# A change to a kernel

A Trainium2 kernel in raw Bass. Each change is traced through the code before it is run; then its result is given, and at the end why.

## The inputs

From the reference program:

~~~python
D_MODEL = 1024
BATCH = 1
SEQ = 512
DEPTH = 1
HEAD_DIM = 64
D_MIX = D_MODEL
D_CONV = D_MIX // 2
D_ATTN = D_MIX - D_CONV
N_HEADS = D_ATTN // HEAD_DIM
CONV_WIDTH = 3
DILATED_BRANCHES = ((128, 1), (512, 4), (2048, 16))
BLOCK = 128
D_FF = ((-(-8 * D_MODEL // 3) + 255) // 256) * 256
D_IN = 3 * D_CONV + 3 * D_ATTN
EPS = 1e-6
SSM_WIDTH = D_MODEL // 2
SSM_GROUP = 16
SSM_GROUPS = SSM_WIDTH // SSM_GROUP
SSM_STATE = 64
SSM_CHUNK_MAX = 512
DT_MIN = 1e-3
DT_MAX = 1e-1
ATTN_HEADS = 8
ATTN_WIDTH = ATTN_HEADS * HEAD_DIM
IDX_HEADS = 8
IDX_DIM = 64
IDX_SCALE = (IDX_HEADS * IDX_DIM) ** -0.5
TOPK_MAX = 256
Q_BLOCK = 128
RMS_EPS = 1e-6
IN_WIDTHS = (
    SSM_WIDTH,
    SSM_WIDTH,
    ATTN_WIDTH,
    HEAD_DIM,
    HEAD_DIM,
    ATTN_WIDTH,
    IDX_HEADS * IDX_DIM,
    IDX_DIM,
    IDX_HEADS,
    D_MODEL,
    D_MODEL,
)
IN_COLS = sum(IN_WIDTHS)
IN_SPLITS = tuple(int(s) for s in np.cumsum(IN_WIDTHS)[:-1])
_drawn_inputs = setup_inputs
def setup_inputs(seed=0):
    out = dict(first_inputs(seed))
    for name, value in second_inputs(seed + 1).items():
        if name != "x":
            out[name + "_2"] = value
    return out
def setup_inputs(seed=0):
    import zlib
    import numpy as np
    out = dict(_drawn_inputs(seed))
    spreads = {}
    factors = {'norm_g_2': 8.0,
     'b_mod_2': 8.0,
     'a_re_2': 64.0,
     'a_im_2': 64.0,
     'b_re_2': 64.0,
     'b_im_2': 64.0,
     'c_re_2': 64.0,
     'c_im_2': 64.0,
     'log_dt_2': 64.0,
     'b_glu_2': 57.596}
    for name, (base, spread) in spreads.items():
        noise = np.random.default_rng([zlib.crc32(name.encode()), seed]).standard_normal(out[name].shape)
        drawn = base * np.exp(spread * noise) if base else spread * noise
        out[name] = __import__('jax').numpy.asarray(drawn.astype(out[name].dtype))
    for name, factor in factors.items():
        out[name] = (out[name] * factor).astype(out[name].dtype)
    return out
~~~

## The kernel

This version passes the check below. Parts that the changes do not touch are left out, as marked.

~~~python
import concourse.bass as bass
from concourse import mybir
from contextlib import ExitStack
import numpy as np
F32 = mybir.dt.float32
F32R = mybir.dt.float32r
I32 = mybir.dt.int32
ALU = mybir.AluOpType
ACT = mybir.ActivationFunctionType
AX = mybir.AxisListType
P = 128
S = 512
TB = S // P
D = 1024
KD = D // P
HALF = D // 2
KH = HALF // P
HD = 64
NPAIR = 4
# ... lines 20 to 26 left out
IDX_SCALE = float((8 * 64) ** -0.5)
G2, NST, GP = 32, 64, 16
NCH = G2 * NST // P
# ... lines 30 to 40 left out
N_IX = N_KV + 2
N_S5 = N_IX + 2 * NPAIR
# ... lines 43 to 47 left out
OFF = [0, 512, 896, 1152, 1280]
V_GMIX, V_CONV, V_GCONV, V_GATT, V_GFFN, V_C, V_NG, V_BMOD, V_BGLU, V_DSK, V_FG, V_GQ, V_GK = \
    0, 8, 20, 24, 28, 36, 44, 52, 76, 84, 88, 96, 97
NV1 = 98
W_ARE, W_AIM, W_LDT = 0, 16, 32
NV2 = 48
C_ID, C_DG, C_BD, C_M1, C_END = 0, 128, 256, 384, 896
# ... lines 55 to 65 left out
class Steps:
    def __init__(self, eng, sem):
        self.eng, self.sem, self.base, self.k, self.i, self.per = eng, sem, 0, 0, None, 0
    def mark(self, ins):
        ins.then_inc(self.sem, 1)
        self.k += 1
        return self.k
    def need(self, k=None):
        k = self.k if k is None else k
        self.eng.wait_ge(self.sem, self.base + k if self.i is None else self.i * self.per + (self.base + k))
# ... lines 76 to 80 left out
def program(nc, io):
    (x, g_mix, w_in, conv_w, g_q, g_k, g_conv_out, g_attn_out, w_out, g_ffn, w_gate, w_up, w_down,
     c_2, norm_g_2, w_mod_2, b_mod_2, w_in_2, a_re_2, a_im_2, b_re_2, b_im_2, c_re_2, c_im_2,
     d_skip_2, log_dt_2, w_glu_2, b_glu_2, w_a_o_2, w_b_o_2, w_out_2, final_g_2, consts) = io[:-1]
    out = io[-1]
    e_dram = nc.dram_tensor("rotations", [NCH, P, 2, S], F32, kind="Internal").ap()
    with ExitStack() as ctx:
        base = (nc.sbuf_base + 63) // 64 * 64
        top = [base]
        def at(name, shape, dt=F32, off=None):
            size = 4 * int(np.prod(shape[1:]))
            if off is None:
                off = top[0]
                top[0] += (size + 31) // 32 * 32
            return nc.alloc_sbuf_tensor_at(name, shape, dt, offset=off)
        def sem(name):
            return ctx.enter_context(nc.semaphore(name))
        PB = [ctx.enter_context(nc.psum_tensor(f"bank{b}", [P, S], F32)) for b in range(8)]
        SB, TBANK, OB = (PB[4], PB[5]), (PB[6], PB[2]), PB[7]
        xT = at("xT", [P, KD, S])
        hH, hL = at("hH", [P, KD, S], F32R), at("hL", [P, KD, S], F32R)
# ... lines 102 to 104 left out
        cst = at("cst", [P, C_M1])
        vec, svec = at("vec", [P, NV1]), at("svec", [P, NV2])
        ones = at("ones", [P, P])
        epst = at("epst", [P, 1])
        csil, mod, gs = at("csil", [P, KD]), at("mod", [P, 3 * KD]), at("gs", [P, KD])
        mx, nmx, rs, rinv = (at(n, [P, 8]) for n in ("mx", "nmx", "rs", "rinv"))
        sm = at("sm", [P, 24])
        sp = at("sp", [P, 20, NCH])
        spi = at("spi", [P, NCH], I32)
        hbg, ldt = at("hbg", [P, KH]), at("ldt", [P, 2])
        m8 = at("m8", [P, 3, 8])
# ... lines 116 to 122 stand in the diff
            at(n, [P, S], F32, A0 + 2048 * j) for j, n in enumerate(names))
        cuP = at("cuP", [P, S + 2], F32, A0 + 2048 * 13)
        mixH, mixL = at("mixH", [P, KD, S], F32R, A0 + 32768), at("mixL", [P, KD, S], F32R, A0 + 49152)
        macc = at("macc", [P, 3 * D], F32, A0 + 65536)
        mraw = [at(f"mraw{s}", [P, D], F32, A0 + 77824 + 4096 * s) for s in range(2)]
        ssc, ssa = at("ssc", [P, S], F32, A0 + 86016), at("ssa", [P, S], F32, A0 + 88064)
        rc, ra = at("rc", [P, S], F32, A0), at("ra", [P, S], F32, A0 + 2048)
        nt1, nt2 = at("nt1", [P, S], F32, A0 + 4096), at("nt2", [P, S], F32, A0 + 6144)
        wo1, wo2 = at("wo1", [P, S], F32, A0 + 8192), at("wo2", [P, S], F32, A0 + 10240)
# ... lines 132 to 152 left out
        r1, gt, ut, sg, a32, sqx = (at(n, [P, S], F32, B0 + 26624 + 2048 * j) for j, n in
# ... lines 154 to 164 left out
        kvraw, kiraw = at("kvraw", [P, S], F32, B0), at("kiraw", [P, S], F32, B0 + 2048)
        xaS = at("xaS", [P, S], F32, B0 + 20480)
        mask1 = at("mask1", [P, S], F32, B0 + 40960)
        pw = at("pw", [P, 2, LEVELS, NCH], F32, B0 + 43008)
# ... lines 169 to 176 stand in the diff
        gfree = [sem(f"gfree{s}") for s in range(2)]
# ... lines 178 to 186 stand in the diff
        tr_mm, t_free, pv, o_free, yo_rdy = (sem(n) for n in ("tr_mm", "t_free", "pv", "o_free", "yo_rdy"))
        ssum, ssm, rr, nt_done = (sem(n) for n in ("ssum", "ssm", "rr", "nt_done"))
        x1_rdy, x1h, x1l = sem("x1_rdy"), sem("x1h"), sem("x1l")
        sg_rdy, a32_rdy, ah_rdy, a_done, dn_done = (sem(n) for n in ("sg_rdy", "a32_rdy", "ah_rdy", "a_done", "dn_done"))
        mod_mm, pw_rdy, e_out = sem("mod_mm"), sem("pw_rdy"), sem("e_out")
        sq2_rdy, sq2_used, h2f, h2h, h2_done = (sem(n) for n in ("sq2_rdy", "sq2_used", "h2f", "h2h", "h2_done"))
        trig_a, trig_r = sem("trig_a"), sem("trig_r")
        kdup, bd_rdy, s5_tr, s5_ev, bb_rdy, rot_rdy = (
            sem(n) for n in ("kdup", "bd_rdy", "s5_tr", "s5_ev", "bb_rdy", "rot_rdy"))
        kv_tr, kv_ev, ix_ready, relu_rdy, r_used = (sem(n) for n in ("kv_tr", "kv_ev", "ix_ready", "relu_rdy", "r_used"))
        xa_rdy, bu_done, bu_free, h_rdy, y_mm, y_free, yg_rdy, ya_h, ya_done = (
            sem(n) for n in ("xa_rdy", "bu_done", "bu_free", "h_rdy", "y_mm", "y_free", "yg_rdy", "ya_h", "ya_done"))
        e_full = [sem(f"e_full{s}") for s in range(2)]
        e_used = sem("e_used")
        th_rdy, y2h, y2_done, ybh, yb_done = (
            sem(n) for n in ("th_rdy", "y2h", "y2_done", "ybh", "yb_done"))
        mg_rdy, mgh, mg_done = sem("mg_rdy"), sem("mgh"), sem("mg_done")
        x3_rdy, xf_rdy, xf_tr, ot_done, fin = (sem(n) for n in ("x3_rdy", "xf_rdy", "xf_tr", "ot_done", "fin"))
        def wait(eng, s, v):
            if not (isinstance(v, int) and v <= 0):
                eng.wait_ge(s, v)
        class Slot:
            def __init__(self, first, j=0, per=0, i=0):
                c = first + j
                self.par = c % 2
                self.n = c + per * i if isinstance(i, int) else i * per + c
                self.half = c // 2 + per // 2 * i if isinstance(i, int) else i * (per // 2) + c // 2
                self.gf = self.half - (KF // 2 if c >= N_KV else 0)
            def next(self, k=2):
                s = Slot(0)
                s.par, s.n, s.half, s.gf = self.par, self.n + k, self.half + k // 2, self.gf + k // 2
                return s
# ... lines 219 to 221 left out
            eng.wait_ge(gfree[s.par], s.gf + 1)
        def blk(t, k):
            return t[:, k * P:(k + 1) * P]
# ... lines 225 to 232 stand in the diff
                wait(sp_, lo_done, s.n - 1)
                dst = raw[s.par][:].rearrange("p (k c) -> p k c", k=shape)[:, :, 0:width]
                sp_.dma_start(dst, src).then_inc(w_full[s.par], 16)
# ... lines 236 to 273 left out
            def at_(i, last):
                s = Slot(N_AT + 1, 0, 2, i)
                wait(sp_, lo_done, s.n - 1)
                for e in range(2):
                    dst = raw[s.par][:].rearrange("p (k e c) -> p k e c", k=KH, e=2)[:, :, e, :]
                    src = w_glu_2[0].rearrange("(k p) c -> p k c", p=P)[:, :, bass.ds(i * P + e * HALF, P)]
                    sp_.dma_start(dst, src).then_inc(glu_full if e else w_full[s.par], 16)
# ... lines 281 to 285 left out
            with sp_.Fori(0, KD // 2) as i:
                load(Slot(N_AB, 0, 2, i), cols(w_a_o_2, i * (2 * P), 2 * P), 2 * P, KH)
                load(Slot(N_AB, 1, 2, i), cols(w_b_o_2, i * (2 * P), 2 * P), 2 * P, KH)
            with sp_.Fori(0, KD // 2) as i:
                for s in range(2):
                    load(Slot(N_O2, s, 2, i), cols(w_out_2, i * (2 * P) + s * P))
            for t in range(TB):
                sp_.wait_ge(fin, t + 1)
                sp_.dma_start(out[0, t * P:(t + 1) * P, :], out_tok[:, t, :]).then_inc(out_done, 16)
            sp_.wait_ge(out_done, 16 * TB)
# ... lines 296 to 317 stand in the diff
                    pool.dma_start(mraw[m % 2][:], w_mod_2[0][bass.ds(i * (2 * P) + (m // 3) * P, P),
                                                             (m % 3) * D:(m % 3 + 1) * D]).then_inc(m_full[m % 2], 16)
            pool.wait_ge(pw_rdy, 1)
            pool.wait_ge(pv, 2 * NPAIR)
            st = Steps(pool, pstep)
            with pool.Fori(0, NCH // 2) as i:
# ... lines 324 to 347 left out
            for e, (b, c) in enumerate(((b_re_2, c_re_2), (b_im_2, c_im_2))):
                pool.dma_start(braw[:, e], b[0].rearrange("(s g) n p -> (g n) s p", g=2)).then_inc(s5_in, 16)
                pool.dma_start(craw[:, e], c[0].rearrange("(k g) p n -> (g p) k n", g=8)).then_inc(s5_in, 16)
            pool.wait_ge(s5_ev, 2)
            pool.wait_ge(s5_cv, 1)
# ... lines 353 to 359 left out
            def rotations(c, i):
                pool.wait_ge(e_used, i * 4 + (c + 1))
                src = e_dram[bass.ds(i * 4 + c, 1)] if not isinstance(i, int) else e_dram[i * 4 + c:i * 4 + c + 1]
                pool.dma_start(ebuf[c % 2][:], src.rearrange("a p e t -> (a p) e t")).then_inc(e_full[c % 2], 16)
# ... lines 364 to 388 left out
        def _(pe):
            mm = nc.tensor.matmul
            def transposes(dst, srcs, idn=ident):
                for t, src in enumerate(srcs):
                    m, kk = src.shape[1], src.shape[0]
                    ins = nc.tensor.transpose(dst[0:m, t * P:t * P + kk], src, idn[0:kk, 0:kk])
                return ins
            def products(s, terms):
                pe.wait_ge(lo_done, s.n + 1)
                for k, rh, rl, o, a, z in terms:
                    mm(o, blk(wH[s.par], k), rh, start=a, stop=False)
                    mm(o, blk(wH[s.par], k), rl, start=False, stop=False)
                    ins = mm(o, blk(wL[s.par], k), rh, start=False, stop=z)
                ins.then_inc(slot_used, 1)
            def project(s, m=P, each=None):
                wait(pe, gfree[s.par], s.gf)
                pe.wait_ge(lo_done, s.n + 1)
                o = PB[s.par][0:m, :]
                for k in range(KD):
                    a, b = wH[s.par][:, k * P:k * P + m], wL[s.par][:, k * P:k * P + m]
                    if each is not None:
                        pe.wait_ge(each, k + 1)
                    mm(o, a, hH[:, k, :], start=(k == 0), stop=False)
                    mm(o, a, hL[:, k, :], start=False, stop=False)
                    ins = mm(o, b, hH[:, k, :], start=False, stop=(k == KD - 1))
                ins.then_inc(slot_used, 1)
# ... lines 415 to 424 left out
            def attend(a, v, vcol):
# ... lines 426 to 431 left out
                wait(pe, o_free, a + 1)
                for hh in range(2):
                    r = slice(HD * hh, HD * hh + HD)
                    pe.wait_ge(t_free, a * 8 + (4 * hh + 4 + 2))
                    for kb in range(TB):
                        ins = mm(OB[r, P * kb:S], v[:, kb, vcol(hh)], pT[:, hh, OFF[kb]:OFF[kb + 1]],
                                 start=(kb == 0), stop=(kb == TB - 1), skip_group_check=True)
                    ins.then_inc(pv, 1)
# ... lines 440 to 459 stand in the diff
                for e, sq in enumerate((sqq, sqk)):
                    mm(SB[e][:], bdones, sq[:], start=True, stop=True).then_inc(ss_mm, 1)
            def mix(i, last):
                for j in range(3):
                    project(Slot(3, j, 6, i))
                freed(pe, Slot(2, 0, 6, i))
                transposes(PB[3], [vT[:, blkc(b)] for b in range(TB)]).then_inc(vtr, 1)
# ... lines 467 to 469 left out
                if not last:
                    qkv(6, i)
                pe.wait_ge(vt_done, i + 1)
# ... lines 473 to 479 stand in the diff
                mix(i, False)
            mix(NPAIR - 1, True)
            pe.wait_ge(ssum, 1)
            mm(PB[4][:], ones[:], ssc[:], start=True, stop=True).then_inc(ssm, 1)
            pe.wait_ge(ssum, 2)
            mm(PB[5][:], ones[:], ssa[:], start=True, stop=True).then_inc(ssm, 1)
            for c in range(3 * KD):
                ins = mm(PB[6][:, c:c + 1], macc[:, blkc(c)], ones[:, 0:1], start=True, stop=True)
            ins.then_inc(mod_mm, 1)
# ... lines 489 to 496 left out
            mm(PB[4][:], ones[:], ss1[:], start=True, stop=True).then_inc(ssm, 1)
# ... lines 498 to 501 left out
            def down(i, first, last):
                for s in range(2):
# ... lines 504 to 510 left out
                    for d in (range(KD) if not first or s else (2, 3, 4, 5, 6, 7, 0, 1)):
# ... lines 512 to 516 left out
                        ins = mm(PB[d][:], blk(wL[s], d), rh, start=False, stop=z, skip_group_check=True)
                        if z and d < KD - 1:
                            ins.then_inc(dn_done, 1)
                    ins.then_inc(slot_used, 1)
# ... lines 521 to 524 left out
            for d in range(KD):
                pe.wait_ge(sq2_rdy, d + 1)
                mm(PB[0][:], ones[:], (sqx, a32)[d % 2][:], start=(d == 0), stop=(d == KD - 1),
                   skip_group_check=True).then_inc(sq2_used, 1)
# ... lines 529 to 557 left out
            def y_out(j, c):
# ... lines 559 to 562 left out
                for e, h in enumerate(((hr0, hr1)[c % 2], (hi0, hi1)[c % 2])):
                    ins = mm(OB[:], cpS[:, c, e, :], h[:], start=False, stop=(c == 3 and e == 1), skip_group_check=True)
                ins.then_inc(y_mm, 1)
            def s5(j, last):
                pe.wait_ge(bb_rdy, j + 1)
                pe.wait_ge(xa_rdy, j + 1)
                for c in range(4):
                    pe.wait_ge(bu_free, j * 4 + (c + 1))
                    r = slice(32 * c, 32 * c + 32)
                    for e in range(2):
                        ins = mm((SB if c % 2 == 0 else TBANK)[e][:], bbS[r, e, :], xaS[r, :], start=True, stop=True)
# ... lines 574 to 604 left out
            pe.wait_ge(y2_done, KH)
            pe.wait_ge(yb_done, KH)
# ... lines 607 to 612 left out
            def to_tokens(i):
                for s in range(2):
                    pe.wait_ge(xf_rdy, i * 2 + (s + 1))
                    wait(pe, ot_done, i * 2 + 1)
                    transposes(TBANK[s], [(t3, t4)[s][:, blkc(b)] for b in range(TB)]).then_inc(xf_tr, 1)
# ... lines 618 to 625 left out
            for t in range(TB):
                ins = mm(PB[4][:, t:t + 1], gr[:, blkc(t)], ones[:, 0:1], start=True, stop=True)
            ins.then_inc(ssm, 1)
        @block.scalar
        def _(act):
            A = nc.scalar.activation
            def copy(o, i_, scale=1.0):
                return A(o, i_, ACT.Copy, scale=scale)
            def split_hi(s):
                act.wait_ge(w_full[s.par], s.half * 16 + 16)
                wait(act, slot_used, s.n - 1)
                copy(wH[s.par][:], raw[s.par][:]).then_inc(hi_done, 1)
            def used(s):
                act.wait_ge(slot_used, s.n + 1)
            def rsqrt(o, ps, scale, k, done):
                act.wait_ge(ssm, k)
                A(o, ps, ACT.Ln, bias=epst[:, 0:1], scale=scale).then_inc(astep, 1)
                a_n[0] += 1
                act.wait_ge(astep, a_n[0])
                A(o, o, ACT.Exp, scale=-0.5).then_inc(done, 1)
            a_n = [0]
# ... lines 647 to 669 stand in the diff
            def qkv(first, i, a):
                s = [Slot(first, j, 6, i) for j in range(3)]
                wait(act, qn_rdy, a)
                wait(act, ss_mm, a * 2)
                for sl, dst, sq in ((s[0], qraw, sqq), (s[1], kraw, sqk)):
                    used(sl)
                    copy(dst[:], PB[sl.par][:])
                    A(sq[:], PB[sl.par][:], ACT.Square).then_inc(gfree[sl.par], 1)
                    split_hi(sl.next())
                used(s[2])
                wait(act, vtr, a)
                copy(vT[:], PB[s[2].par][:]).then_inc(gfree[s[2].par], 1)
            def head_rsqrt(a):
                for e, r in enumerate((rq, rk)):
                    act.wait_ge(ss_mm, a * 2 + (e + 1))
                    A(r[:], SB[e][:], ACT.Ln, bias=epst[:, 0:1], scale=1.0 / HD).then_inc(ss_rd, 1)
                    act.wait_ge(ss_rd, a * 2 + (e + 1))
                    A(r[:], r[:], ACT.Exp, scale=-0.5).then_inc(rs_rdy, 1)
            def softmax(a):
                for hh in range(2):
                    act.wait_ge(nm, a * 2 + (hh + 1))
                    for b in range(TB):
                        c = 4 * hh + b
                        l = L[:, hh, CB[b]:CB[b + 1]]
                        ins = A(l, l, ACT.Exp, bias=nmx[:, c:c + 1], accum_out=rs[:, c:c + 1])
                    ins.then_inc(ex, 1)
            def p_evac(a):
                for hh in range(2):
                    for kb in range(TB):
                        act.wait_ge(tr_mm, a * 8 + (4 * hh + kb + 1))
                        n = S - P * kb
                        copy(pT[:, hh, OFF[kb]:OFF[kb + 1]], TBANK[kb % 2][:, 0:n]).then_inc(t_free, 1)
            def mix(i, last):
# ... lines 703 to 705 left out
                if not (isinstance(i, int) and i == 0):
                    wait(act, ych, i + 1)
                copy(u_s[:], PB[u.par][:]).then_inc(gfree[u.par], 1)
# ... lines 709 to 715 left out
                A(dyn(mixH, i), yc[:], ACT.Identity, scale=vec[:, bass.ds(i + V_GCONV, 1)]).then_inc(ych, 1)
# ... lines 717 to 791 left out
            with act.Fori(0, NPAIR) as i:
# ... lines 793 to 798 left out
                for hh in range(2):
                    for b in range(1, TB):
# ... lines 801 to 803 left out
                        A(relu_b[u % 2][:, 0:P * (b + 1)], SB[u % 2][:, 0:P * (b + 1)], ACT.Relu,
                          scale=IDX_SCALE).then_inc(relu_rdy, 1)
# ... lines 806 to 866 left out
            with act.Fori(0, KD // 2) as i:
# ... lines 868 to 871 left out
                for e in range(2):
                    act.wait_ge(mg_rdy, i * 2 + (e + 1))
                    copy(dyn(hH, i * 2 + e), dyn(tga, i * 2 + e), 0.5).then_inc(mgh, 1)
            def out2(i, last):
                for s in range(2):
# ... lines 877 to 883 left out
                    A((t3, t4)[s][:], dyn(xT, d), ACT.Identity, scale=vec[:, bass.ds(d + V_FG, 1)]).then_inc(xf_rdy, 1)
# ... lines 885 to 888 left out
            A(sm[:, 12:16], PB[4][:, 0:4], ACT.Ln, bias=epst[:, 0:1], scale=1.0 / D).then_inc(astep, 1)
            a_n[0] += 1
            act.wait_ge(astep, a_n[0])
            A(sm[:, 16:20], sm[:, 12:16], ACT.Exp, scale=-0.5).then_inc(rr, 1)
        @block.vector
        def _(dve):
            v = nc.vector
            TT, TS, STT = v.tensor_tensor, v.tensor_scalar, v.scalar_tensor_tensor
            MU, AD, SU = ALU.mult, ALU.add, ALU.subtract
# ... lines 898 to 903 left out
            def split_lo(s):
                dve.wait_ge(hi_done, s.n + 1)
                TT(wL[s.par][:], raw[s.par][:], wH[s.par][:].bitcast(F32), SU).then_inc(lo_done, 1)
            def used(s):
                dve.wait_ge(slot_used, s.n + 1)
            def newton(r, ss, scale, ta, tb):
                mark(TS(ta, ss, scale, EPS, MU, AD))
                mark(TT(tb, r, r, MU))
                need()
                mark(TT(tb, tb, ta, MU))
                need()
                mark(TS(tb, tb, -0.5, 1.5, MU, AD))
                need()
                return mark(TT(r, r, tb, MU))
            for s, n in ((sc_free, 2), (m_used, 3), (r_used, 3), (bu_free, 2), (e_used, 2), (h_rdy, 1), (ot_done, 1), (ya_done, 1)):
                for _ in range(n):
# ... lines 920 to 955 stand in the diff
                for f in fs:
                    need()
                    mark(f())
            MAGIC, PI, TWO_PI = 12582912.0, 3.1415925, 6.283185307179586
            LN2H, LN2L = 0.693359375, -2.12194440e-4
            def exp(dst, src):
                z, n, r, p = par(8), par(9), par(10), par(11)
                seq(lambda: TS(z, src, -87.0, 88.0, ALU.max, ALU.min),
                    lambda: TS(n, z, 1.4426950408889634, MAGIC, MU, AD),
                    lambda: TS(n, n, MAGIC, None, SU),
                    lambda: STT(r, n, -LN2H, z, MU, AD),
                    lambda: STT(r, n, -LN2L, r, MU, AD),
                    lambda: TS(p, r, 1 / 5040, None, MU))
                for c in (1 / 720, 1 / 120, 1 / 24, 1 / 6, 1 / 2, 1.0):
                    seq(lambda: STT(p, p, c, r, AD, MU))
                seq(lambda: TS(n, n, 127.0, None, AD),
                    lambda: v.tensor_copy(spi[:], n),
                    lambda: TS(spi[:], spi[:], 23, None, ALU.logical_shift_left),
# ... lines 974 to 979 stand in the diff
            C3 = TWO_PI - C1 - C2
            th, n, r, t = par(2), par(9), par(4), par(10)
            seq(lambda: TT(th, aim, par(0), MU),
                lambda: TS(n, th, 1 / TWO_PI, MAGIC, MU, AD),
                lambda: TS(n, n, MAGIC, None, SU),
                lambda: STT(th, n, -C1, th, MU, AD),
                lambda: STT(th, n, -C2, th, MU, AD),
                lambda: STT(th, n, -C3, th, MU, AD),
                lambda: TS(r, th, PI, -PI, ALU.min, ALU.max),
                lambda: TS(par(5), th, TWO_PI / 4, None, AD),
                lambda: TS(t, par(5), PI, -TWO_PI, ALU.is_gt, MU),
                lambda: TT(par(5), par(5), t, AD),
# ... lines 992 to 997 stand in the diff
            seq(lambda: TT(nr, par(1), cs, MU),
                lambda: TS(nr, nr, -1.0, None, AD),
                lambda: TT(ni, par(1), sn, MU),
# ... lines 1001 to 1006 left out
                lambda: TT(crr, crr, t, AD),
                lambda: TT(crr, crr, rd, MU),
                lambda: TT(cri, ni, are, MU),
# ... lines 1010 to 1015 stand in the diff
                c, s = pw[:, 0, k, :], pw[:, 1, k, :]
                need()
                mark(TT(par(9), c, s, SU))
                mark(TT(par(10), c, s, AD))
                need()
                mark(STT(pw[:, 1, k + 1, :], c, 2.0, s, MU, MU))
# ... lines 1022 to 1024 left out
            def qk_norm(a):
# ... lines 1026 to 1028 left out
                STT(kn[:], kraw[:], vec[:, V_GK:V_GK + 1], rk[:], MU, MU).then_inc(qn_rdy, 1)
            def score_max(a, masks):
                for hh in range(2):
# ... lines 1032 to 1038 left out
                    TS(nmx[:, 4 * hh:4 * hh + 4], mx[:, 4 * hh:4 * hh + 4], -1.0, None, MU).then_inc(nm, 1)
            def normalise(a):
                for hh in range(2):
# ... lines 1042 to 1044 left out
                    for b in range(TB):
                        l = L[:, hh, CB[b]:CB[b + 1]]
                        ins = TS(l, l, rinv[:, 4 * hh + b:4 * hh + b + 1], None, MU)
                    ins.then_inc(pn, 1)
            def mod_rows(i, ms):
                for m in ms:
                    dve.wait_ge(m_full[m % 2], i * 48 + 16 * (m // 2 + 1))
                    wait(dve, m_used, i * 6 + m + 1)
                    o = macc[:, (m % 3) * D:(m % 3 + 1) * D]
                    STT(o, mraw[m % 2][:], col(csil, i * 2 + m // 3), o, MU, AD).then_inc(m_used, 1)
            def mix(i, last):
# ... lines 1056 to 1062 left out
                TS(cv[:], cuP[:, 2:S + 2], col(vec, i + (V_CONV + 8)), None, MU).then_inc(gfree[gc.par], 1)
# ... lines 1064 to 1070 left out
                wait(dve, ych, i + 1)
# ... lines 1072 to 1079 left out
                if not last:
                    split_lo(Slot(3, 3, 6, i).next())
                    mod_rows(i, range(2, 4))
                    split_lo(Slot(3, 4, 6, i).next())
                    mod_rows(i, range(4, 6))
                    split_lo(Slot(3, 5, 6, i).next())
                else:
                    mod_rows(i, range(2, 6))
# ... lines 1088 to 1096 stand in the diff
                mix(i, False)
                st.leave(NPAIR - 1)
            mix(NPAIR - 1, True)
            need()
            v.memset(ss1[:], 0.0).then_inc(ssum, 1)
            v.memset(nt1[:], 0.0).then_inc(ssum, 1)
            dve.wait_ge(mod_mm, 1)
# ... lines 1104 to 1112 stand in the diff
                for s in range(2):
                    sl, d = Slot(N_WO, s, 2, i), i * 2 + s
                    used(sl)
                    mark(TT(wo1[:], PB[s][:], rc[:], MU))
                    TT(wo2[:], PB[2 + s][:], ra[:], MU).then_inc(gfree[s], 1)
                    need()
                    mark(TT(dyn(xT, d), dyn(xT, d), wo1[:], AD))
                    freed(dve, sl)
                    need()
                    TT(dyn(xT, d), dyn(xT, d), wo2[:], AD).then_inc(x1_rdy, 1)
                    split_lo(sl.next())
                    dve.wait_ge(x1h, d + 1)
                    mark(TT(ss1[:], ss1[:], sqx[:], AD))
                    STT(dyn(hL, d), dyn(xT, d), col(vec, d + V_GFFN), dyn(hH, d).bitcast(F32), MU, SU).then_inc(x1l, 1)
                    need()
                    mark(v.memset(m8[:, 0, 0:1], 0.0))
# ... lines 1129 to 1135 stand in the diff
                g_, u_ = Slot(N_FF, 0, 2, i), Slot(N_FF, 1, 2, i)
                used(g_)
                TT(gt[:], PB[0][:], r1[:], MU).then_inc(gfree[0], 1)
                split_lo(g_.next())
                used(u_)
                TT(ut[:], PB[1][:], r1[:], MU).then_inc(gfree[1], 1)
                split_lo(u_.next())
                dve.wait_ge(sg_rdy, i + 1)
                freed(dve, u_)
                TT(a32[:], sg[:], ut[:], MU).then_inc(a32_rdy, 1)
                dve.wait_ge(ah_rdy, i + 1)
                TT(dyn(aL, i), a32[:], dyn(aH, i).bitcast(F32), SU).then_inc(a_done, 1)
                mark(v.memset(m8[:, 0, 0:1], 0.0))
                st.leave(KF)
            with dve.Fori(0, KF // 2) as i:
                for s in range(2):
                    split_lo(Slot(N_DN, s, 2, i).next())
            for d in range(KD):
                if d < KD - 1:
                    dve.wait_ge(dn_done, d + 1)
                else:
                    dve.wait_ge(slot_used, N_DN + KF)
# ... lines 1158 to 1164 stand in the diff
                STT(hL[:, d, :], (sg, a32)[d % 2][:], mod[:, d:d + 1], hH[:, d, :].bitcast(F32), AD, SU
                    ).then_inc(h2_done, 1)
            for d in range(KD):
                wait(dve, h2_done, d - 1)
                STT((sg, a32)[d % 2][:], xT[:, d, :], gs[:, d:d + 1], r1[:], MU, MU).then_inc(h2f, 1)
# ... lines 1170 to 1172 left out
            dve.wait_ge(s5_in, 64)
            dve.wait_ge(e_out, 16 * NCH)
# ... lines 1175 to 1182 left out
            for g2 in range(2):
                r = slice(HD * g2, HD * g2 + HD)
                mark(TT(bdg[r, 0, :, GP * g2:GP * g2 + GP], tb_[0][r], tb_[1][r], SU))
                ins = TT(bdg[r, 1, :, GP * g2:GP * g2 + GP], tb_[2][r], tb_[3][r], AD)
            ins.then_inc(bd_rdy, 1)
            for k, (raw_, dst) in enumerate(((kvraw, kn), (kiraw, k2))):
                freed(dve, Slot(N_KV, k))
                v.tensor_copy(dst[0:HD, :], raw_[0:HD, :])
                v.tensor_copy(dst[HD:P, :], raw_[0:HD, :]).then_inc(kdup, 1)
                split_lo(Slot(N_KV, k).next())
            for e in range(2):
                dve.wait_ge(s5_tr, 3 + e)
                for g2 in range(2):
                    src = PB[4 + e][0:HD, :].rearrange("n (s g q) -> n s g q", g=2, q=GP)[:, :, g2, :]
                    ins = TS(cTt[HD * g2:HD * g2 + HD, e, :, GP * g2:GP * g2 + GP], src, (1.0, -1.0)[e], None, MU)
            ins.then_inc(s5_cv, 1)
# ... lines 1199 to 1201 left out
            with dve.Fori(0, NPAIR) as i:
                q, z = Slot(N_IX, 0, 2, i), Slot(N_IX, 1, 2, i)
                split_lo(q.next())
                for hh in range(2):
                    for b in range(1, TB):
                        u = 3 * hh + b - 1
                        dve.wait_ge(relu_rdy, i * 6 + (u + 1 + 2))
                        wait(dve, r_used, i * 6 + u + 1)
# ... lines 1210 to 1223 left out
            def take8(m):
                need(m)
                settled(dve)
                for b in range(3):
                    w = work[:, CB[b + 1]:CB[b + 2]]
                    mark(v.match_replace(w, m8[:, b, :], w, GONE))
            def gelu_low(j):
                dve.wait_ge(ya_h, j + 1)
# ... lines 1232 to 1238 stand in the diff
                    dve.wait_ge(bu_done, q + 1)
                    dve.wait_ge(e_full[c % 2], j * 32 + 16 * (c // 2 + 1))
                    dve.wait_ge(h_rdy, q + 1)
# ... lines 1242 to 1256 left out
                    need(a)
                    TT(t1[:], gr[:], co, MU)
                    need()
# ... lines 1260 to 1268 stand in the diff
            with dve.Fori(1, KH - 1) as j:
                st.enter(j - 1, S5_STEPS)
                s5(j, False)
                st.leave(KH - 2)
            s5(KH - 1, True)
            gelu_low(KH - 1)
# ... lines 1275 to 1283 left out
            def att(i, last):
# ... lines 1285 to 1291 left out
                STT(dyn(sza, i), thg[:], 1.0, dyn(sza, i), AD, MU).then_inc(gfree[1], 1)
                dve.wait_ge(y2h, i + 1)
                STT(dyn(y2L, i), dyn(sza, i), 0.5, dyn(y2H, i).bitcast(F32), MU, SU).then_inc(y2_done, 1)
# ... lines 1295 to 1301 left out
                STT(dyn(ybL, i), dyn(szb, i), 1.0, dyn(ybH, i).bitcast(F32), MU, SU).then_inc(yb_done, 1)
# ... lines 1303 to 1307 left out
            with dve.Fori(0, KD // 2) as i:
                st.enter(i, 3)
                for s, tg in enumerate((tga, tgb)):
# ... lines 1311 to 1313 left out
                    STT(dyn(tg, i * 2 + 1), dyn(tg, i * 2 + 1), 1.0, PB[s + 2][:], AD, MU).then_inc(gfree[s], 1)
# ... lines 1315 to 1320 left out
                for e in range(2):
                    d = i * 2 + e
                    dve.wait_ge(mgh, d + 1)
                    STT(dyn(hL, d), dyn(tga, d), 0.5, dyn(hH, d).bitcast(F32), MU, SU).then_inc(mg_done, 1)
# ... lines 1325 to 1328 left out
            def residual(i, j, last=False):
                sl, d, s = Slot(N_O2, j, 2, i), i * 2 + j, j % 2
                used(sl)
                STT(dyn(xT, d), PB[s][:], col(mod, d + 2 * KD), dyn(xT, d), MU, AD).then_inc(x3_rdy, 1)
# ... lines 1333 to 1352 left out
                st.leave(KD // 2 - 2)
            residual(KD // 2 - 1, 0, True)
            tokens(KD // 2 - 2)
# ... lines 1356 to 1362 stand in the diff
                TS(out_tok[:, t, :], out_tok[:, t, :], sm[:, 16 + t:17 + t], None, MU).then_inc(fin, 1)
_INS = ["x", "g_mix", "w_in", "conv_w", "g_q", "g_k", "g_conv_out", "g_attn_out", "w_out", "g_ffn", "w_gate", "w_up",
        "w_down", "c_2", "norm_g_2", "w_mod_2", "b_mod_2", "w_in_2", "a_re_2", "a_im_2", "b_re_2", "b_im_2", "c_re_2",
        "c_im_2", "d_skip_2", "log_dt_2", "w_glu_2", "b_glu_2", "w_a_o_2", "w_b_o_2", "w_out_2", "final_g_2"]
# ... lines 1367 to 1379 left out
~~~

## The check

Each version is built for the chip and then run in the instruction-level simulator with its race detector on. The run must end, and the outputs must be finite and agree with the reference within bounds. A version can fail by a data race, a semaphore race, a deadlock, NaN or inf, wrong values, a read of memory that it has not written, or a refusal by the build. The simulator fills memory that was never written with NaN and refuses most reads of bytes that still belong to an earlier tile. The race detector takes semaphore waits and drains, with what follows from them, as order. Queue order serves between TensorE's matmuls and transposes, except in the row-tile case below; on another engine it does not order a compute instruction's write after an earlier compute instruction's read, whatever the distance. It also counts as data races, when nothing orders them, two engines on one PSUM bank and 32-partition quadrant, reads included; two matmuls from different row tiles of one tiling mode into one bank and quadrant; and two Pool instructions in which different Q7 cores both read or both write the same 16 partitions, the cores being counted from each operand's start partition. A wait on an engine's compute instruction covers its earlier compute instructions. Most reads of SBUF or PSUM bytes last written under another tensor's name are refused, padding included.

## Change 1, to the kernel above

~~~diff
--- before.py
+++ after.py
@@ -116,7 +116,7 @@
         ident, diag, bdones = cst[:, C_ID:C_DG], cst[:, C_DG:C_BD], cst[:, C_BD:C_M1]
         A0 = top[0]
         aH, aL = at("aH", [P, KF, S], F32R, A0), at("aL", [P, KF, S], F32R, A0 + 4 * KF * S)
-        x_tok, xn_tok = at("x_tok", [P, TB, D], F32, A0), at("xn_tok", [P, TB, D], F32, A0 + 16384)
+        x_tok = at("x_tok", [P, TB, D], F32, A0)
         row1, row2 = at("row1", [P, P], F32, A0 + 32768), at("row2", [P, P], F32, A0 + 33280)
         names = ["qraw", "kraw", "vT", "u_s", "sqq", "sqk", "rq", "rk", "cv", "yc", "sqc", "yo", "sqa"]
         (qraw, kraw, vT, u_s, sqq, sqk, rq, rk, cv, yc, sqc, yo, sqa) = (
@@ -169,8 +169,9 @@
         vt2 = at("vt2", [P, TB, HD], F32, B0 + 43008)
         wtok = at("wtok", [P, TB, 8], F32, B0 + 44032)
         assert B0 + 44160 <= nc.sbuf_usable_end
-        x_in, cst_in, mask_in, glu_full, vec_in, s5_in, out_done = (
-            sem(n) for n in ("x_in", "cst_in", "mask_in", "glu_full", "vec_in", "s5_in", "out_done"))
+        x_in = [sem(f"x_in{t}") for t in range(TB)]
+        cst_in, mask_in, glu_full, vec_in, vecp_in, svec_in, s5_in, out_done = (
+            sem(n) for n in ("cst_in", "mask_in", "glu_full", "vec_in", "vecp_in", "svec_in", "s5_in", "out_done"))
         w_full = [sem(f"w_full{s}") for s in range(2)]
         hi_done, lo_done = sem("hi_done"), sem("lo_done")
         slot_used = sem("slot_used")
@@ -178,9 +179,10 @@
         m_full = [sem(f"m_full{s}") for s in range(2)]
         m_used = sem("m_used")
         vstep, astep, pstep = sem("vstep"), sem("astep"), sem("pstep")
-        pe_pre, pre_done, init_v, init_a = (sem(n) for n in ("pe_pre", "pre_done", "init_v", "init_a"))
-        ss0, r0d, xn_done, hin_done, vec_rdy, s5_cv = (
-            sem(n) for n in ("ss0", "r0d", "xn_done", "hin_done", "vec_rdy", "s5_cv"))
+        pe_pre, vec_cp, init_v, init_p = (sem(n) for n in ("pe_pre", "vec_cp", "init_v", "init_p"))
+        r0d, xt_mm, xt_done, sq0_rdy, sq0_used, h1f, h1h, h1_done, vec_rdy, s5_cv = (
+            sem(n) for n in ("r0d", "xt_mm", "xt_done", "sq0_rdy", "sq0_used", "h1f", "h1h", "h1_done", "vec_rdy",
+                             "s5_cv"))
         ss_mm, ss_rd, rs_rdy, qn_rdy = (sem(n) for n in ("ss_mm", "ss_rd", "rs_rdy", "qn_rdy"))
         vtr, vt_done, ych = sem("vtr"), sem("vt_done"), sem("ych")
         sc_ready, sc_free, nm, ex, pn = (sem(n) for n in ("sc_ready", "sc_free", "nm", "ex", "pn"))
@@ -225,8 +227,9 @@
         block = ctx.enter_context(nc.Block())
         @block.sync
         def _(sp_):
+            sp_.dma_start(cst[:], consts[:, 0:C_M1]).then_inc(cst_in, 16)
             for t in range(TB):
-                sp_.dma_start(x_tok[:, t, :], x[0, t * P:(t + 1) * P, :]).then_inc(x_in, 16)
+                sp_.dma_start(x_tok[:, t, :], x[0, t * P:(t + 1) * P, :]).then_inc(x_in[t], 16)
             def cols(w, c, n=P):
                 return w[0].rearrange("(k p) c -> p k c", p=P)[:, :, bass.ds(c, n)]
             def load(s, src, width=P, shape=KD):
@@ -296,22 +299,16 @@
         @block.gpsimd
         def _(pool):
             g = nc.gpsimd
-            pool.dma_start(cst[:], consts[:, 0:C_M1]).then_inc(cst_in, 16)
-            pool.dma_start(mask1[:], consts[:, C_M1:C_END]).then_inc(mask_in, 16)
-            rows = [(g_mix, V_GMIX, 8), (g_conv_out, V_GCONV, 4), (g_attn_out, V_GATT, 4), (g_ffn, V_GFFN, 8),
-                    (c_2, V_C, 8), (norm_g_2, V_NG, 8), (b_mod_2, V_BMOD, 24), (b_glu_2, V_BGLU, 8),
-                    (d_skip_2, V_DSK, 4)]
-            for v, r, n in rows:
-                pool.dma_start(row1[r:r + n, :], v.rearrange("a (n p) -> (a n) p", p=P)).then_inc(vec_in, 16)
             pool.dma_start(row1[V_CONV:V_CONV + 12, :],
-                           conv_w.rearrange("a w (n p) -> (a w n) p", p=P)).then_inc(vec_in, 16)
-            pool.dma_start(row1[V_FG:V_FG + 8, :], final_g_2.rearrange("(n p) -> n p", p=P)).then_inc(vec_in, 16)
+                           conv_w.rearrange("a w (n p) -> (a w n) p", p=P)).then_inc(vecp_in, 16)
+            pool.dma_start(row1[V_FG:V_FG + 8, :], final_g_2.rearrange("(n p) -> n p", p=P)).then_inc(vecp_in, 16)
             for r, v in ((V_GQ, g_q), (V_GK, g_k)):
                 for e in range(2):
-                    pool.dma_start(row1[r:r + 1, e * HD:(e + 1) * HD], v).then_inc(vec_in, 16)
-            for r, v in ((W_ARE, a_re_2), (W_AIM, a_im_2)):
-                pool.dma_start(row2[r:r + NCH, :], v[0].rearrange("(s g) n -> s (g n)", g=2)).then_inc(vec_in, 16)
-            pool.dma_start(ldt[W_LDT:W_LDT + NCH, :], log_dt_2[0].rearrange("(s g) -> s g", g=2)).then_inc(vec_in, 16)
+                    pool.dma_start(row1[r:r + 1, e * HD:(e + 1) * HD], v).then_inc(vecp_in, 16)
+            pool.dma_start(mask1[:], consts[:, C_M1:C_END]).then_inc(mask_in, 16)
+            g.memset(macc[:], 0.0)
+            g.memset(ssc[:], 0.0)
+            g.memset(ssa[:], 0.0).then_inc(init_p, 1)
             with pool.Fori(0, NPAIR) as i:
                 for m in range(6):
                     pool.wait_ge(m_used, i * 6 + (m + 2))
@@ -440,20 +437,27 @@
             for s in (y_mm, y_mm, ix_ready, xf_tr):
                 pe.nop().then_inc(s, 1)
             pe.wait_ge(cst_in, 16)
-            pe.wait_ge(vec_in, 16 * 18)
+            pe.wait_ge(svec_in, 16 * 3)
             pe.wait_ge(r0d, 1)
-            nc.tensor.transpose(PB[6][:, 0:NV1], row1[0:NV1, :], ident[0:NV1, 0:NV1]).then_inc(pe_pre, 1)
             nc.tensor.transpose(PB[7][:, 0:NV2], row2[0:NV2, :], ident[0:NV2, 0:NV2]).then_inc(pe_pre, 1)
-            for f in range(2 * KD):
-                src = xn_tok if f < KD else x_tok
-                if f == 0:
-                    pe.wait_ge(xn_done, 1)
-                wait(pe, pre_done, f - 1)
-                transposes(PB[f % 2], [src[:, t, (f % KD) * P:(f % KD) * P + P] for t in range(TB)]).then_inc(pe_pre, 1)
-            pe.wait_ge(pre_done, 2 * KD)
-            def qkv(first, i):
+            for t in range(TB):
+                pe.wait_ge(x_in[t], 16)
+                for k in range(KD):
+                    if t == 0 and k == 6:
+                        pe.wait_ge(vec_in, 16 * 9)
+                        pe.wait_ge(vecp_in, 16 * 6)
+                        nc.tensor.transpose(PB[6][:, 0:NV1], row1[0:NV1, :], ident[0:NV1, 0:NV1]).then_inc(pe_pre, 1)
+                        pe.wait_ge(vec_cp, 2)
+                    ins = transposes(PB[k][:, t * P:(t + 1) * P], [x_tok[:, t, k * P:(k + 1) * P]])
+                    if t == TB - 1:
+                        ins.then_inc(xt_mm, 1)
+            for k in range(KD):
+                pe.wait_ge(sq0_rdy, k + 1)
+                mm(PB[0][:], ones[:], (sqx, a32)[k % 2][:], start=(k == 0), stop=(k == KD - 1),
+                   skip_group_check=True).then_inc(sq0_used, 1)
+            def qkv(first, i, each=None):
                 for j in range(3):
-                    project(Slot(first, j, 6, i))
+                    project(Slot(first, j, 6, i), each=None if j else each)
             def head_sums(a, ks):
                 freed(pe, ks)
                 pe.wait_ge(sc_free, a * 8 + 2)
@@ -473,7 +477,7 @@
                 attend(i, vtok, lambda hh: slice(HD * hh, HD * hh + HD))
                 if not last:
                     head_sums(i + 1, Slot(7, 0, 6, i))
-            qkv(0, 0)
+            qkv(0, 0, h1_done)
             freed(pe, Slot(0, 2))
             head_sums(0, Slot(1))
             with pe.Fori(0, NPAIR - 1) as i:
@@ -647,23 +651,30 @@
             def load_set(n):
                 nc.scalar.add_instruction(mybir.InstLoadActFuncSet(
                     name=nc.get_next_instruction_name(), act_func_set_id=n, ins=[], outs=[]))
+            for r, v in ((W_ARE, a_re_2), (W_AIM, a_im_2)):
+                act.dma_start(row2[r:r + NCH, :], v[0].rearrange("(s g) n -> s (g n)", g=2)).then_inc(svec_in, 16)
+            act.dma_start(ldt[W_LDT:W_LDT + NCH, :], log_dt_2[0].rearrange("(s g) -> s g", g=2)).then_inc(svec_in, 16)
+            for v, r, n in [(g_mix, V_GMIX, 8), (g_conv_out, V_GCONV, 4), (g_attn_out, V_GATT, 4), (g_ffn, V_GFFN, 8),
+                            (c_2, V_C, 8), (norm_g_2, V_NG, 8), (b_mod_2, V_BMOD, 24), (b_glu_2, V_BGLU, 8),
+                            (d_skip_2, V_DSK, 4)]:
+                act.dma_start(row1[r:r + n, :], v.rearrange("a (n p) -> (a n) p", p=P)).then_inc(vec_in, 16)
+            load_set(6)
+            for k in range(KD):
+                act.wait_ge(xt_done, k + 1)
+                wait(act, sq0_used, k - 1)
+                A((sqx, a32)[k % 2][:], xT[:, k, :], ACT.Square).then_inc(sq0_rdy, 1)
+            split_hi(Slot(0))
             act.wait_ge(init_v, 1)
-            act.wait_ge(x_in, 16 * TB)
-            for t in range(TB):
-                ins = A(xn_tok[:, t, :], x_tok[:, t, :], ACT.Square, accum_out=sm[:, t:t + 1])
-            ins.then_inc(astep, 1)
+            act.wait_ge(sq0_used, KD)
+            A(r1[:], PB[0][:], ACT.Ln, bias=epst[:, 0:1], scale=1.0 / D).then_inc(astep, 1)
             a_n[0] += 1
             act.wait_ge(astep, a_n[0])
-            A(sm[:, 4:8], sm[:, 0:4], ACT.Ln, bias=epst[:, 0:1], scale=1.0 / D).then_inc(astep, 1)
-            a_n[0] += 1
-            act.wait_ge(astep, a_n[0])
-            A(sm[:, 8:12], sm[:, 4:8], ACT.Exp, scale=-0.5).then_inc(ss0, 1)
-            split_hi(Slot(0))
+            A(r1[:], r1[:], ACT.Exp, scale=-0.5).then_inc(rr, 1)
             split_hi(Slot(1))
+            for k in range(KD):
+                act.wait_ge(h1f, k + 1)
+                copy(hH[:, k, :], (sg, a32)[k % 2][:]).then_inc(h1h, 1)
             act.wait_ge(vec_rdy, 1)
-            for k in range(KD):
-                act.wait_ge(pe_pre, 2 + k + 1)
-                A(hH[:, k, :], PB[k % 2][:], ACT.Identity, scale=vec[:, V_GMIX + k:V_GMIX + k + 1]).then_inc(hin_done, 1)
             A(csil[:], vec[:, V_C:V_C + KD], ACT.Silu).then_inc(trig_a, 1)
             act.wait_ge(trig_r, 1)
             A(sp[:, 6:8, :], sp[:, 4:6, :], ACT.Sin).then_inc(trig_a, 1)
@@ -920,36 +931,14 @@
                     dve.nop().then_inc(s, 1)
             v.memset(epst[:], EPS).then_inc(init_v, 1)
             v.memset(ones[:], 1.0)
-            v.memset(macc[:], 0.0)
-            v.memset(ssc[:], 0.0)
-            m_init = mark(v.memset(ssa[:], 0.0))
-            dve.wait_ge(vec_in, 16 * 18)
+            mark(v.memset(cuP[:, 0:2], 0.0))
+            dve.wait_ge(svec_in, 16 * 3)
             for e in range(2):
                 ins = v.tensor_copy(row2[32:48, e * HD:(e + 1) * HD], ldt[32:48, e:e + 1].broadcast_to([NCH, HD]))
             ins.then_inc(r0d, 1)
-            dve.wait_ge(ss0, 1)
-            need(newton(sm[:, 8:12], sm[:, 0:4], 1.0 / D, sm[:, 12:16], sm[:, 16:20]))
-            for t in range(TB):
-                ins = TS(xn_tok[:, t, :], x_tok[:, t, :], sm[:, 8 + t:9 + t], None, MU)
-            ins.then_inc(xn_done, 1)
-            dve.wait_ge(pe_pre, 2)
-            v.tensor_copy(vec[:], PB[6][:, 0:NV1])
-            ins = v.tensor_copy(svec[:], PB[7][:, 0:NV2])
-            mark(ins)
-            need()
-            mark(TS(hbg[:], vec[:, V_BGLU + KH:V_BGLU + 2 * KH], 0.5, None, MU))
-            TS(vec[:, V_GQ:V_GQ + 1], vec[:, V_GQ:V_GQ + 1], HD ** -0.5, None, MU).then_inc(vec_rdy, 1)
-            split_lo(Slot(0))
-            for k in range(KD):
-                dve.wait_ge(pe_pre, 2 + k + 1)
-                dve.wait_ge(hin_done, k + 1)
-                STT(hL[:, k, :], PB[k % 2][:], vec[:, V_GMIX + k:V_GMIX + k + 1], hH[:, k, :].bitcast(F32),
-                    MU, SU).then_inc(pre_done, 1)
-            for k in range(KD):
-                dve.wait_ge(pe_pre, 2 + KD + k + 1)
-                v.tensor_copy(xT[:, k, :], PB[k % 2][:]).then_inc(pre_done, 1)
-            split_lo(Slot(1))
-            mark(v.memset(cuP[:, 0:2], 0.0))
+            dve.wait_ge(pe_pre, 1)
+            v.tensor_copy(svec[:], PB[7][:, 0:NV2]).then_inc(vec_cp, 1)
+            dve.wait_ge(vec_cp, 1)
             def par(k):
                 return sp[:, k, :]
             def seq(*fs):
@@ -974,6 +963,8 @@
                     lambda: STT(dst, p, 1.0, spi[:].bitcast(F32), AD, MU))
             are, aim = svec[:, 0:NCH], svec[:, NCH:2 * NCH]
             exp(par(0), svec[:, 2 * NCH:3 * NCH])
+            dve.wait_ge(pe_pre, 2)
+            v.tensor_copy(vec[:], PB[6][:, 0:NV1]).then_inc(vec_cp, 1)
             seq(lambda: TT(par(12), are, par(0), MU))
             exp(par(1), par(12))
             C1, C2 = 6.28125, 1.93500518798828125e-3
@@ -992,6 +983,24 @@
                 lambda: TS(par(5), par(5), PI, -PI, ALU.min, ALU.max))
             need()
             v.tensor_copy(par(3), par(5)).then_inc(trig_r, 1)
+            mark(TS(hbg[:], vec[:, V_BGLU + KH:V_BGLU + 2 * KH], 0.5, None, MU))
+            TS(vec[:, V_GQ:V_GQ + 1], vec[:, V_GQ:V_GQ + 1], HD ** -0.5, None, MU).then_inc(vec_rdy, 1)
+            for k in range(KD):
+                dve.wait_ge(xt_mm, k + 1)
+                v.tensor_copy(xT[:, k, :], PB[k][:]).then_inc(xt_done, 1)
+            split_lo(Slot(0))
+            dve.wait_ge(rr, 1)
+            need(newton(r1[:], PB[0][:], 1.0 / D, gt[:], ut[:]))
+            def h1_low(k):
+                dve.wait_ge(h1h, k + 1)
+                TT(hL[:, k, :], (sg, a32)[k % 2][:], hH[:, k, :].bitcast(F32), SU).then_inc(h1_done, 1)
+            for k in range(KD):
+                wait(dve, h1_done, k - 1)
+                STT((sg, a32)[k % 2][:], xT[:, k, :], vec[:, V_GMIX + k:V_GMIX + k + 1], r1[:], MU, MU).then_inc(h1f, 1)
+                if k:
+                    h1_low(k - 1)
+            h1_low(KD - 1)
+            split_lo(Slot(1))
             dve.wait_ge(trig_a, 2)
             sn, cs = par(6), par(7)
             nr, ni, den, rd, crr, cri = (par(k) for k in (12, 13, 14, 8, 15, 16))
@@ -1010,6 +1019,7 @@
                 lambda: TT(t, nr, aim, MU),
                 lambda: TT(cri, cri, t, SU),
                 lambda: TT(cri, cri, rd, MU))
+            split_lo(Slot(0).next())
             mark(v.tensor_copy(pw[:, 0, 0, :], cs))
             mark(v.tensor_copy(pw[:, 1, 0, :], sn))
             for k in range(LEVELS - 1):
@@ -1088,9 +1098,9 @@
                 dve.wait_ge(o_free, i + 2)
                 mark(TT(ssa[:], ssa[:], sqa[:], AD))
                 mark(STT(dyn(mixL, i + KH), yo[:], col(vec, i + V_GATT), dyn(mixH, i + KH).bitcast(F32), MU, SU))
-            need(m_init)
-            dve.wait_ge(trig_a, 1)
-            for j in range(3):
+            dve.wait_ge(init_p, 1)
+            dve.wait_ge(mask_in, 16)
+            for j in range(1, 3):
                 split_lo(Slot(0, j).next())
             with dve.Fori(0, NPAIR - 1) as i:
                 st.enter(i, MIX_STEPS)
@@ -1104,9 +1114,9 @@
             mark(TT(mod[:], PB[6][:, 0:3 * KD], vec[:, V_BMOD:V_BMOD + 3 * KD], AD))
             need()
             mark(STT(gs[:], mod[:, KD:2 * KD], 1.0, vec[:, V_NG:V_NG + KD], AD, MU))
-            dve.wait_ge(rr, 1)
+            dve.wait_ge(rr, 2)
             need(newton(rc[:], PB[4][:], 1.0 / HALF, nt1[:], nt2[:]))
-            dve.wait_ge(rr, 2)
+            dve.wait_ge(rr, 3)
             need(newton(ra[:], PB[5][:], 1.0 / HALF, nt1[:], nt2[:]))
             with dve.Fori(0, KD // 2) as i:
                 st.enter(i, 8)
@@ -1129,7 +1139,7 @@
                 st.leave(KD // 2)
             need()
             v.memset(m8[:, 0, 0:1], 0.0).then_inc(ssum, 1)
-            dve.wait_ge(rr, 3)
+            dve.wait_ge(rr, 4)
             need(newton(r1[:], PB[4][:], 1.0 / D, gt[:], ut[:]))
             with dve.Fori(0, KF) as i:
                 st.enter(i, 1)
@@ -1158,7 +1168,7 @@
                 TT(xT[:, d, :], xT[:, d, :], PB[d][:], AD).then_inc(x1_rdy, 1)
             v.memset(cTt[:], 0.0)
             mark(v.memset(bdg[:], 0.0))
-            dve.wait_ge(rr, 4)
+            dve.wait_ge(rr, 5)
             need(newton(r1[:], PB[0][:], 1.0 / D, gt[:], ut[:]))
             def h2_low(d):
                 dve.wait_ge(h2h, d + 1)
@@ -1232,7 +1242,6 @@
                 STT(dyn(yaL, j), yg[:], 1.0, dyn(yaH, j).bitcast(F32), MU, SU).then_inc(ya_done, 1)
             def s5(j, last):
                 for c in range(4):
-                    split_lo(Slot(N_S5 + 1, c, 6, j).next())
                     q = j * 4 + c
                     br, bi = (b[:] for b in (SB if c % 2 == 0 else TBANK))
                     co, si = ebuf[c % 2][:, 0, :], ebuf[c % 2][:, 1, :]
@@ -1260,9 +1269,10 @@
                     TT(t2[:], gi[:], si, MU)
                     TT(t3[:], gr[:], si, MU)
                     TT(t4[:], gi[:], co, MU).then_inc(e_used, 1)
+                    split_lo(Slot(N_S5 + 1, c, 6, j).next())
+                    take8(m)
                     if c == 3 and not last:
                         split_lo(Slot(N_S5 + 1, 4, 6, j).next())
-                    take8(m)
                 split_lo(Slot(N_S5 + 1, 4 if last else 5, 6, j).next())
             split_lo(Slot(N_S5).next())
             s5(0, False)
@@ -1356,7 +1366,7 @@
             residual(KD // 2 - 1, 1, True)
             tokens(KD // 2 - 1)
             v.memset(m8[:, 0, 0:1], 0.0).then_inc(ssum, 1)
-            dve.wait_ge(rr, 5)
+            dve.wait_ge(rr, 6)
             dve.wait_ge(ot_done, KD + 1)
             need(newton(sm[:, 16:20], PB[4][:, 0:4], 1.0 / D, sm[:, 12:16], sm[:, 8:12]))
             for t in range(TB):
~~~

### Trace

1. Inventory, in diff order.
- `xn_tok` goes; `x_tok` stays at A0, 16384 bytes.
- `x_in` becomes four semaphores. `vecp_in`, `svec_in`, `vec_cp`, `init_p`, `xt_mm`, `xt_done`, `sq0_*` and `h1*` come. `init_a`, `pre_done`, `ss0`, `xn_done` and `hin_done` go.
- Sync loads `cst` first, then four x blocks.
- Pool keeps six `row1` DMAs and the mask, and gains memsets of `macc`, `ssc` and `ssa`.
- PE transposes row2 to PB[7], row1 to PB[6] and raw x to PB[0..7], then sums squares in PB[0]. `project` may wait per k.
- ACT issues 3+9 DMAs, squares, forms r1 and copies hH.
- DVE takes a new prologue order, and Slot 2's low split moves forward.
- `rr` thresholds rise by one.
- In `s5`, `split_lo` moves behind `e_used`.

2. DMA counts. ACT's `svec_in` has a_re, a_im and ldt, 48 in all; PE and DVE wait `16 * 3`. `vec_in` has nine rows, 144; PE waits `16 * 9`. `vecp_in` has conv, final_g and 2x2 halves, 96; PE waits `16 * 6`. Rows covered are 0-8, 8-20, 20-24, 24-28, 28-36, 36-44, 44-52, 52-76, 76-84, 84-88, 88-96, 96 and 97: all 98. Each wait is for the full sum, so shared counts are sound. Each `x_in[t]` gets 16.

3. Is row2 complete for its transpose? Rows 0-31 come by DMA, rows 32-47 by the DVE copy from `ldt` after `svec_in`, with `r0d`. PE waits both. Source and destination start at partition 32. Closed.

4. Banks PB[7] and PB[6]. PE: row2 to PB[7], `pe_pre` 1; t=0, k=0..5 write PB[0..5]; row1 to PB[6], `pe_pre` 2; `wait_ge(vec_cp, 2)`; then k=6, 7. DVE copies PB[7] (`vec_cp` 1), runs `exp`, waits `pe_pre` 2 and copies PB[6] (`vec_cp` 2). PE touches neither bank while DVE reads it. No circle: DVE's second copy needs only row1's transpose, which needs DMAs and `r0d`, raised earlier on DVE.

5. Is `vec` visible to DVE's own later reads? The copy increments only `vec_cp`, and DVE waits only for 1. The following `seq` calls mark later DVE instructions and `need()` them before `hbg` and the V_GQ scaling, and such a wait covers the earlier copy. `svec` is waited for by `wait_ge(vec_cp, 1)`.

6. x transposes. At t=3, k=0..7 raise `xt_mm` 1..8, each covering t=0..2 of that bank. DVE reads PB[k] after k+1 while PE is in later banks. ACT reads xT[k] after `xt_done` k+1.

7. Squares. k=0 writes sqx, k=1 a32; k=2 waits `sq0_used` 1, k=3 waits 2, k=7 waits 6. PE's first sum overwrites PB[0] after `sq0_rdy` 1, which follows xT[0]'s copy out of PB[0]. `ones` was set on DVE before `xt_done`. Its start flag clears bank 0 once, k=0 only. Closed.

8. r1. ACT waits `init_v` (epst) and `sq0_used` 8; Ln, `astep` 1, Exp, `rr` 1. DVE waits `rr` 1, then newton reads PB[0] with temporaries gt and ut. The two reads of bank 0 are ordered. Newton's marks and waits also cover the xT copies, which DVE then reads.

9. h1. k=0 writes sg; k=1 writes a32, last read by PE before `sq0_used` 8. ACT copies after `h1f` k+1; `h1_low(k)` waits `h1h` k+1. At k=2 DVE waits `h1_done` 1, so both readers of sg are finished; at k=7 it waits 6, reached in iteration 6. `h1_low(7)` gives 8.

10. Could project(Slot 0) hit PB[0] while it is read? `gfree` is not waited at gf=0. Before the first matmul stand `lo_done` 1 and `wait_ge(each, 1)`; `h1_done` 1 follows newton and, through `rr`, ACT's Ln. All xT copies precede it too, which covers PB[1] and the later banks. Each k has its own wait, so hH[k] and hL[k] exist.

11. Overlays. x_tok spans A0 to A0+16384, over qraw..rk. ACT writes qraw only after `slot_used` 1, behind PE's last x_tok read. cuP at A0+26624 was under xn_tok, now under nothing live, so its early memset survives. row1 and row2 lie under mixH, written after PE has passed. r1..sqx span B0+26624 to B0+38912, below mask1 at B0+40960. Other overlays of B0 are in lines left out.

12. Pool memsets. They write SBUF fp32, disjoint from mraw at A0+77824..86016: macc ends at 77824, ssc starts at 86016. DVE waits `init_p` 1, raised by the last, before `mod_rows`. Pool orders no bytes between them, since the three outputs are disjoint. `need(m_init)` is replaced by this; the lost `trig_a` 1 is under the earlier wait for 2.

13. Prologue circle? ACT: squares, hi 0, r1, hi 1, eight hH copies, `vec_rdy`, Silu, `trig_r`, Sin, then qkv. DVE: `trig_r`, `vec_rdy`, xT, lo 0, newton, h1, lo 1, `trig_a` 2, lo 2. Both DVE signals precede what ACT waits for. lo 2 needs hi 2, which needs `slot_used` 1 and load 2; load 2 needs `lo_done` 1. All are available before. Then j=1, 2 split slots 3 and 4, so order and count hold.

14. ACT tables: `load_set(6)` stands before Square, Ln and Exp. The Trainium skill's ScalarE page says a back-end pass places a load before any activation needing one, and that one set holds both exp and ln. The number's meaning is not printed; nothing shown contradicts it.

15. `rr`: one new increment at the start; DVE thresholds 2, 3, 4, 5, 6 replace 1..5. `a_n` counts itself. The final newton writes its sm temporaries first, so dropping the early sm writes leaves nothing unread-before-write there.

16. s5. Order stays c=0,1,2,3,(4),(5). Step c splits slot N_S5+3+c, with slots up to N_S5+2 split before the loop. Could PE need that low half before producing `bu_done` for step c? By the printed arrangement, two slots are ahead of step 0, and one is added per step, so a step's inputs lean on splits of earlier steps. `hi_done` was formerly met with no DVE work of step c, so waiting later cannot starve. PE's and ACT's inner lines are left out. `take8(m)` still waits for its own mark.

17. Forecast. No fault is found. The riskiest access is project(Slot 0) writing PB[0] after the norm sum; `pe.wait_ge(each, k + 1)` closes it. What remains open is hidden B0 overlays and the unseen s5 order. A pass is expected.

Verdict before the run: it passes the check (chance of passing: 83 in 100).

### Result

The version passed the check.

## Why change 1 passed

A near version failed with a data race:

~~~text
RaceCondition: Single-core race (core 0)
READ(mask1_166) without proper synchronization with prior op WRITE(mask1_166) that updates mask_in to 16, but this READ only waited on mask_in >= 0. The prior op is SDMA packets on SWDGE queue 0 (qPoolDynamic) engines 0,1,2,3,4,5,6,7,8,9,10,11,12,13,14,15 (#6 on engine 0).
Prior Instruction I-522 :  PL DMACopy out=[dt.float32@mask1_166_set:[[512, 128], [1, 512]]] in=[dt.float32@in_constants_dram_set+384:[[896, 128], [1, 512]]] queue=qPoolDynamic mode=Copy oob_is_err=True cce_op=AluOpType.bypass single_packet=False ant_dge_precooked=False  update:S[mask_in]+=16
[cut]
~~~

From that version to this one:

~~~diff
--- before.py
+++ after.py
@@ -1100,4 +1100,5 @@
                 mark(STT(dyn(mixL, i + KH), yo[:], col(vec, i + V_GATT), dyn(mixH, i + KH).bitcast(F32), MU, SU))
             dve.wait_ge(init_p, 1)
+            dve.wait_ge(mask_in, 16)
             for j in range(1, 3):
                 split_lo(Slot(0, j).next())
~~~

The place that could most easily break is the load of `mask1`. In the kernel before the change, Pool issued it ahead of the `row1` DMAs, the `row2` DMAs and the `ldt` DMA, and DVE waited for `vec_in` at `16 * 18`. The Trainium skill's DMA page says SWDGE posts its increment on all 16 engines, each increment landing only after that engine's earlier writes. That wait therefore covered the earlier mask load. Whether a left-out line also waited on `mask_in` there is not printed.

The change removes DVE's wait, moves the mask load behind the six `vecp_in` DMAs, and sends the other rows from ACT. No `vecp_in` count can now cover the mask. The message agrees: the write is "#6 on engine 0", the seventh Pool DMA counting from 0, and the read "only waited on mask_in >= 0".

The two versions differ only in `dve.wait_ge(mask_in, 16)`, placed before the first `mix`. It waits for the full count, at which the skill says all data has landed. The reading instruction is cut from the message; it is likely DVE's masking in `score_max(a, masks)`. The rule comes from the message and the DMA page: a reader's wait for the load's own full count, or for that of a later DMA that covers it, orders it behind the load.

On a chip. No chip run of this version is shown, and a pass in the simulator leaves that open.

The trace in hindsight. The forecast was right, but no step decided the real risk. Step 1 lists the mask load only as something Pool keeps, and step 12 treats `init_p` without the `mask_in` wait beside it. Nobody asked what the removed `vec_in` wait had covered, so the closing choice of `project(Slot 0)` missed it.

Step 16 argues that `hi_done` "was formerly met with no DVE work of step c, so waiting later cannot starve"; this does not follow, since a later `split_lo` delays `lo_done` for PE. It rests on left-out lines, as does the overlay remark in step 11; step 14's table set is a guess. The pass settles the doubts about B0 overlays and the s5 order for the checker. The recounted numbers of the other steps hold.

To carry over. When a change removes a wait on a shared DMA semaphore or reorders loads on a queue, list every earlier load that wait covered, and find for each reader a full-count wait that still covers it.
